# Two-layer trunk: RWKV mixer, top-k sparse attention, gated FFNs, adaptive modulation

A Trainium2 kernel in Tile, and a series of changes to it. Each change is traced through the code, then its result is given.

The kernel runs 1024 tokens of width 1024 through an RWKV mixer layer and a sparse attention layer, each followed by an FFN, in two halves of 512 tokens. The `rwkv_w_rkv` projections run on TensorE with operands split into F32R high and low parts, and their results go to DRAM tiles such as `bkd` and `vad`. The `core` block then works through 16 chunks of 64 tokens, two heads to a 128-partition tile: `load_chunk` fetches operands by DMA, `pre_chunk` builds masked products and centred values, and `chain_chunk` solves for the updates and carries the state `s_cur`. The buffers `ct`, `ttp` and `uv` exist twice and alternate by `c % 2`. Tile derives the semaphores from the accesses to each tile, and tiles of one tag share the slots that `bufs` gives.

## The inputs

The reference program's inputs, by name, type and shape:

~~~text
x: float32 [1, 1024, 1024]
c: float32 [1, 1024]
ada_w: float32 [2, 1024, 6144]
ada_b: float32 [2, 6144]
ln_g: float32 [2, 2, 1024]
ln_b: float32 [2, 2, 1024]
ffn_w_in: float32 [2, 1024, 5632]
ffn_w_out: float32 [2, 2816, 1024]
rwkv_mu: float32 [1, 6, 1024]
rwkv_w_rkv: float32 [1, 3, 1024, 1024]
rwkv_w0: float32 [1, 1024]
rwkv_w1: float32 [1, 1024, 64]
rwkv_w2: float32 [1, 64, 1024]
rwkv_a0: float32 [1, 1024]
rwkv_a1: float32 [1, 1024, 64]
rwkv_a2: float32 [1, 64, 1024]
rwkv_v0: float32 [0, 1024]
rwkv_v1: float32 [0, 1024, 32]
rwkv_v2: float32 [0, 32, 1024]
rwkv_g1: float32 [1, 1024, 160]
rwkv_g2: float32 [1, 160, 1024]
rwkv_k_k: float32 [1, 1024]
rwkv_k_a: float32 [1, 1024]
rwkv_r_k: float32 [1, 16, 64]
rwkv_lnx_g: float32 [1, 1024]
rwkv_lnx_b: float32 [1, 1024]
rwkv_w_out: float32 [1, 1024, 1024]
dsa_w_in: float32 [1, 1024, 1736]
dsa_kv_norm: float32 [1, 128]
dsa_w_uk: float32 [1, 16, 64, 128]
dsa_w_uv: float32 [1, 16, 128, 64]
dsa_w_out: float32 [1, 1024, 1024]
rel_bias: float32 [32, 16]
~~~

## The kernel

This version passes the check below. Parts that the changes do not touch are left out, as marked.

~~~python
import math
from contextlib import ExitStack
import numpy as np
import concourse.bass as bass
import concourse.tile as tile
from concourse import mybir
from concourse._compat import with_exitstack
F32 = mybir.dt.float32
F32R = mybir.dt.float32r
BF16 = mybir.dt.bfloat16
I32 = mybir.dt.int32
I16 = mybir.dt.int16
AF = mybir.ActivationFunctionType
OP = mybir.AluOpType
AX = mybir.AxisListType
PSUM = bass.MemoryType.PSUM
P = 128
T = 1024
D = 1024
KT = D // P
HN = 512
NTT = HN // P
FH = 2816
FT = FH // P
LAG = 2
KAPPA = math.exp(-0.5)
ALPHA = 4.0 ** 0.25
LN_EPS = 1e-5
GN_EPS = 64e-5
RMS_EPS = 1e-6
NEG = -1.0e30
LOWEST = -3.0e38
TOPK = 256
C_ID, C_CEN, C_M, C_M64, C_RST, C_CS, C_CN, C_BLK, C_E4 = 0, 128, 192, 448, 512, 576, 704, 832, 960
C_ALL = 961
def constants():
    a = np.zeros((P, C_ALL), np.float32)
    p = np.arange(P)
    a[:, C_ID:C_ID + P] = np.eye(P)
    a[:, C_CEN:C_CEN + 64] = (p[:, None] % 64 == np.arange(64)[None, :]) - 1 / 64.0
    s, t = p % 64, np.arange(64)
    for e in range(2):
        krow = (p // 64) != e
        a[:, C_M + e * 64:C_M + e * 64 + 64] = (s[:, None] < t[None, :]) & krow[:, None]
        a[:, C_M + 128 + e * 64:C_M + 192 + e * 64] = s[:, None] <= t[None, :]
    a[:, C_M64:C_M64 + 64] = s[:, None] > t[None, :]
    a[:, C_RST:C_RST + 64] = (t != 0)[None, :]
    a[:, C_CS:C_CS + P] = np.where(p[None, :] <= p[:, None], 0.0, LOWEST)
    a[:, C_CN:C_CN + P] = np.where(p[None, :] <= p[:, None], 0.0, NEG)
    a[:, C_BLK:C_BLK + P] = p[:, None] // 64 == p[None, :] // 64
    a[0:P:32, C_E4] = 1.0
    oh = np.zeros((32, 384), np.float32)
    for i in range(384):
        n = 255 - i
        if 0 <= n <= 127:
            if n < 16:
                bk = n
            else:
                bk = min(31, 16 + int(np.float32(np.log(np.float32(n / 16.0))) / math.log(8.0) * 16))
            oh[bk, i] += 1.0
            oh[31, i] -= 1.0
    return a, oh
def dap(ap, off, dims):
    return bass.AP(tensor=ap.tensor, offset=ap.offset + off, ap=[list(d) for d in dims])
@with_exitstack
def trunk(ctx, tc, a, out):
    nc = tc.nc
    S = ctx.enter_context
    def pool(st, name, bufs=1, space=None):
        kw = {} if space is None else {"space": space}
        return st.enter_context(tc.tile_pool(name=name, bufs=bufs, reuse_waits="tile", **kw))
    cp = pool(ctx, "const")
    wp = pool(ctx, "w")
    cur = []
    def banks(st, name, **bufs):
        cur.append((pool(st, name, space=PSUM), bufs))
        st.callback(cur.pop)
    def psx(tag):
        p, bufs = cur[-1]
        return p.tile([P, 512], F32, tag=tag, bufs=bufs[tag], name="ps" + tag)
# ... lines 81 to 83 left out
    V = nc.vector
    A = nc.scalar
    G = nc.gpsimd
    dma = nc.sync.dma_start
    def act(o, i, f=AF.Identity, **kw):
        return A.activation(o, i, f, **kw)
    lastv = [None]
    def sub(eng, lo, x, hi):
        i = eng.tensor_tensor(lo, x, hi.bitcast(F32), op=OP.subtract)
        if eng is V:
            lastv[0] = i
    def hilo(hi, lo, x, eng=G):
        V.tensor_scalar(hi, x, 1.0, None, op0=OP.mult)
        sub(eng, lo, x, hi)
    def gmul(o, x, y):
        G.tensor_tensor(o, x, y, op=OP.mult)
    cst = cp.tile([P, C_ALL], F32, name="cst")
    dma(cst, a["cst"])
    ident = cst[:, C_ID:C_ID + P]
    e4 = cst[:, C_E4:C_E4 + 1]
    NV1, NV2 = 104, 112
    vf = cp.tile([P, NV1 + NV2 + 48], F32, name="vf")
    modf = cp.tile([P, 2, 48], F32, name="modf")
    sa = ExitStack()
    banks(sa, "psA", t=2, u=1, g=2, l=3)
    with ExitStack() as st:
        p0 = pool(st, "p0")
        r1 = p0.tile([P, P], F32, name="r1")
        r2 = p0.tile([P, P], F32, name="r2")
        r3 = p0.tile([P, P], F32, name="r3")
# ... lines 114 to 126 left out
        c8 = p0.tile([8, P], F32, name="c8")
        dma(c8, dap(a["c"], 0, [[P, 8], [1, P]]))
        s8 = p0.tile([8, P], F32, name="s8")
# ... lines 130 to 136 left out
        csr = cp.tile([P, 8, 32], F32, name="csr")
# ... lines 138 to 143 left out
    ommu = cp.tile([P, 48], F32, name="ommu")
    V.tensor_scalar(ommu, mu, -1.0, 1.0, op0=OP.mult, op1=OP.add)
    omka = cp.tile([P, 8], F32, name="omka")
    V.tensor_scalar(omka, kav, -1.0, 1.0, op0=OP.mult, op1=OP.add)
    ones = cp.tile([P, 1], F32, name="ones")
    V.memset(ones, 1.0)
    mhalf = cp.tile([P, 8], F32, name="mhalf")
    V.memset(mhalf, -0.5)
    gne = cp.tile([P, 1], F32, name="gne")
    V.memset(gne, GN_EPS)
    blk = cst[:, C_BLK:C_BLK + P]
    low = [V, V, G]
    def wst():
        return wp.tile([P, 1024], F32, tag="wst", bufs=3, name="wst")
    def split(st, n=1024, step=512):
        hi, lo = [], []
        for c in range(0, n, step):
            m = min(step, n - c)
            h_ = wp.tile([P, 512], F32R, tag="whi", bufs=6, name="whi")
            l_ = wp.tile([P, 512], F32R, tag="wlo", bufs=6, name="wlo")
            A.copy(h_[:, :m], st[:, c:c + m])
            sub(low[0], l_[:, :m], st[:, c:c + m], h_[:, :m])
            low.append(low.pop(0))
            hi.append(h_)
            lo.append(l_)
        return hi, lo
    def wcols(w, off, ld, ncol=P):
        st = wst()
        dma(st[:, :KT * ncol].rearrange("p (k n) -> p k n", n=ncol), dap(w, off, [[ld, P], [P * ld, KT], [1, ncol]]))
        kp = 512 // ncol
        hi, lo = split(st, KT * ncol, kp * ncol)
        v = lambda t: [t[k // kp][:, k % kp * ncol:k % kp * ncol + ncol] for k in range(KT)]
        return v(hi), v(lo)
    def wrows(w, k0, nk, col, ld, perm=False):
        st = wst()
        st3 = st[:, :nk * 512].rearrange("p (k n) -> p k n", n=512)
        if perm:
            for b in range(2):
                dma(st3[64 * b:64 * b + 64], dap(w, (k0 + b) * P * ld + col, [[ld, 64], [64 * ld, 2], [1, 512]]))
        else:
            dma(st3, dap(w, k0 * P * ld + col, [[ld, P], [P * ld, nk], [1, 512]]))
        hi, lo = split(st, nk * 512)
        return hi, lo
    def mm3(o, lh, ll, rh, rl, first, last):
        mm(o, lh, rh, start=first, stop=False)
        mm(o, lh, rl, start=False, stop=False)
        mm(o, ll, rh, start=False, stop=last)
    bank = ["g"]
    def proj_fm(w, off, ld, xhi, xlo, ncol=P, c=slice(0, 512)):
        wh, wl = wcols(w, off, ld, ncol)
        o = psx(bank[0])
        for k in range(KT):
            mm3(o[:ncol, c], wh[k], wl[k], xhi[k][:, c], xlo[k][:, c], k == 0, k == KT - 1)
        return o
    modd = [tc.dram_tile([48, P], F32, name=f"modd{l}") for l in range(2)]
    def ada(l, j0, j1, stage, tmp):
        for j in range(j0, j1):
            o = psx("l")
            for k2 in range(4):
# ... lines 203 to 205 left out
                for i in range(2):
                    k = 2 * k2 + i
                    q = 32 * (k % 4)
                    mm(o[q:q + 32, :], csr[:, k, :], st[:, i * 512:i * 512 + 512], start=k < 4, stop=k >= 4,
                       skip_group_check=True)
                if k2 < 3:
                    yield
            pm = tmp()
            A.copy(pm, o)
            mp = pst()
            for i in range(4):
                mm(mp[:, i:i + 1], pm[:, i * P:(i + 1) * P], e4, start=i == 0, stop=True, skip_group_check=True)
            V.tensor_tensor(modf[:, l, j * 4:j * 4 + 4], mp[:, 0:4], adb[l][:, j * 4:j * 4 + 4], op=OP.add)
            yield
    def take(gen, n=1000):
        for _ in range(n):
            if next(gen, gen) is gen:
                return
    es = [slice(0, 64), slice(64, 128)]
    def weave(ga, na, gb, nb):
        ia = ib = 0
        while ga or gb:
            if ga and (not gb or ia * nb <= ib * na):
                ia += 1
                ga = None if next(ga, ga) is ga else ga
            else:
                ib += 1
                gb = None if next(gb, gb) is gb else gb
    def ada_v(l, j, stage, tmp):
# ... lines 235 to 246 left out
        for i in range(4):
            mm(mp[:, i:i + 1], acc[:, i * P:(i + 1) * P], ones, start=i == 0, stop=True, skip_group_check=True)
        V.tensor_tensor(modf[:, l, j * 4:j * 4 + 4], mp[:, 0:4], adb[l][:, j * 4:j * 4 + 4], op=OP.add)
    def ada_done(l, tmp):
        pt = pst()
        nc.tensor.transpose(pt[:48, :P], modf[:, l, :], ident)
        r = tmp()[:48, :P]
        V.tensor_copy(r, pt[:48, :P])
        dma(modd[l], r)
    hsc = cp.tile([P, 4, 8], F32, name="hsc")
    hbi = cp.tile([P, 4, 8], F32, name="hbi")
    def hin_vec(l, s):
        i = 2 * l + s
        sh = modf[:, l, 24 * s:24 * s + 8]
        sc = modf[:, l, 24 * s + 8:24 * s + 16]
        if i == 0:
            V.tensor_scalar(hsc[:, 0, :], sc, 1.0, None, op0=OP.add)
            V.tensor_copy(hbi[:, 0, :], sh)
        else:
            pl, p_s = (i - 1) // 2, (i - 1) % 2
            V.scalar_tensor_tensor(hsc[:, i, :], sc, 1.0, lng(pl, p_s), op0=OP.add, op1=OP.mult)
            V.scalar_tensor_tensor(hbi[:, i, :], sc, 1.0, lnb(pl, p_s), op0=OP.add, op1=OP.mult)
            V.tensor_tensor(hbi[:, i, :], hbi[:, i, :], sh, op=OP.add)
    BW = 384
    bsd = tc.dram_tile([16, P * (BW + 1)], F32, name="bsd")
    def bias_table():
        st = wst()
        rb_, oh_, gr = st[0:32, 0:16], st[0:32, 128:512], st[0:16, 512:896]
        dma(rb_, a["rel_bias"])
        dma(oh_, a["onehot"])
        o = pst()
        mm(o[:16, 0:BW], rb_, oh_, start=True, stop=True)
        V.tensor_copy(gr, o[:16, 0:BW])
        dma(bsd.rearrange("h (q i) -> h q i", i=BW + 1)[:, :, 0:BW], gr[:, None, :].to_broadcast([16, P, BW]))
    with ExitStack() as st:
        ta = pool(st, "ada0")
        take(ada(0, 0, 4, lambda: ta.tile([P, D], F32, tag="ast", bufs=12, name="ast"),
                 lambda: ta.tile([P, 512], F32, tag="pm", bufs=2, name="pm")))
    hin_vec(0, 0)
    zd = [[tc.dram_tile([HN, D], F32, name=f"z{i}_{h}") for h in range(2)] for i in range(3)]
    bkd = [tc.dram_tile([P, KT, 2, HN], F32, name=f"bkd{h}") for h in range(2)]
    vad = [tc.dram_tile([P, 3, KT, HN], F32, name=f"var{h}") for h in range(2)]
    nsd = [tc.dram_tile([KT, P, HN], F32, name=f"nsd{h}") for h in range(2)]
    tsd = [tc.dram_tile([128, 64, 64], F32, name=f"tsd{h}") for h in range(2)]
# ... lines 291 to 297 left out
    f1 = cp.tile([P, KT, 16], F32, name="f1")
    f2 = cp.tile([P, KT, 16], F32, name="f2")
    hcar = cp.tile([P, KT], F32, name="hcar")
    def ptile(p1, tag="tmp", bufs=7):
        return p1.tile([P, HN], F32, tag=tag, bufs=bufs, name=tag)
    def mixer(hf, p1, h):
        def mix(m, ft):
            t = ptile(p1)
            act(t, h[ft][:, 1:513], scale=ommu[:, m * 8 + ft:m * 8 + ft + 1])
            V.scalar_tensor_tensor(t, h[ft][:, 0:512], mu[:, m * 8 + ft:m * 8 + ft + 1], t, op0=OP.mult, op1=OP.add)
            return t
        return mix
    def rwkv_head(hf, p1, res):
        h = [p1.tile([P, 513], F32, tag="h", bufs=8, name="h") for _ in range(KT)]
# ... lines 312 to 336 left out
        lr = lambda: p1.tile([P, 1024], F32, tag="lr", bufs=2, name="lr")
# ... lines 338 to 342 left out
        gb_ = p1.tile([P, KT, 32], F32, tag="lr2", name="lr2")
        dma(gb_, dap(a["rwkv_g1"], 128, [[160, P], [160 * P, KT], [1, 32]]))
        pa, pg, pg2 = psx("l"), psx("l"), psx("l")
        for ft in range(KT):
            f, l = ft == 0, ft == KT - 1
            xw, xa, xg = mix(3, ft), mix(4, ft), mix(5, ft)
            mm(pa[0:64, :], wa[:, ft, 0:64], xw, start=f, stop=l, skip_group_check=True)
            mm(pa[64:128, :], wa[:, ft, 64:128], xa, start=f, stop=l, skip_group_check=True)
            mm(pg, ga[:, ft, :], xg, start=f, stop=l)
            mm(pg2[:32, :], gb_[:, ft, :], xg, start=f, stop=l)
# ... lines 353 to 355 left out
        act(tw[0:64, :], pa[0:64, :], AF.Tanh)
        A.copy(tw[64:128, :], pa[64:128, :])
        for src, r0, n in ((pg, 0, 128), (pg2, 128, 32)):
            t = ptile(p1)
            act(t[:n, :], src[:n, :], AF.Sigmoid)
            dma(sgd[hf][r0:r0 + n, :], t[:n, :])
        w2 = lr()
        dma(w2[0:64, :], a["rwkv_w2"][0])
# ... lines 364 to 366 left out
    def rwkv_proj(hf, p1, head, between):
# ... lines 368 to 370 left out
        def mix2(m):
            hi, lo = [], []
            for ft in range(KT):
                t = mix(m, ft)
                hi.append(p1.tile([P, HN], F32R, tag="xs", bufs=20, name="xs"))
                lo.append(p1.tile([P, HN], F32R, tag="xs", bufs=20, name="xs"))
                hilo(hi[ft], lo[ft], t, V if ft % 3 == 2 else G)
            return hi, lo
        dd, av = [], []
        rstb = cst[:, None, C_RST:C_RST + 64].to_broadcast([P, 8, 64])
        rst = tmp("rst", 1)
        V.tensor_copy(rst.rearrange("p (c t) -> p c t", t=64), rstb)
        def low_rank_out():
            for ft in range(KT):
                o = psg()
                mm(o, w2[0:64, ft * P:(ft + 1) * P], tw[0:64, :], start=True, stop=True)
                sg = tmp()
                act(sg, o, AF.Sigmoid, bias=w0[:, ft:ft + 1])
                o = psg()
                mm(o, w2[64:128, ft * P:(ft + 1) * P], tw[64:128, :], start=True, stop=True)
                av.append(p1.tile([P, HN], F32, tag="ak", bufs=16, name="av"))
                act(av[ft], o, AF.Sigmoid, bias=a0[:, ft:ft + 1])
# ... lines 393 to 395 left out
                d = p1.tile([P, 8, 65], F32, tag="d", bufs=8, name="d")
# ... lines 397 to 399 left out
        def spill(arr, t):
            if arr in "bk":
                for e in range(2):
                    dma(bkd[hf][64 * e:64 * e + 64, spill.ft, "bk".index(arr) ^ e, :], t[64 * e:64 * e + 64, :])
            else:
                dma(vad[hf][:, "var".index(arr), spill.ft, :], t)
        v3 = lambda t: t.rearrange("p (c t) -> p c t", t=64)
        xh, xl = mix2(1)
        low_rank_out()
        kt, rn = [], []
        def k_rest(ft):
# ... lines 411 to 414 left out
            em = p1.tile([P, 8, 65], F32, tag="em", bufs=2, name="em")
# ... lines 416 to 433 left out
            for e in range(2):
                r0 = 64 * e
                o = pst()
                for c in range(8):
                    mm(o[r0:r0 + 64, c * 64:c * 64 + 64], at[r0:r0 + 64, c * 64:c * 64 + 64],
                       bt[r0:r0 + 64, c * 64:c * 64 + 64], start=c == 0, stop=True, skip_group_check=True)
                V.tensor_tensor(v3(en)[r0:r0 + 64], v3(o)[r0:r0 + 64],
                                cst[r0:r0 + 64, None, C_M64:C_M64 + 64].to_broadcast([64, 8, 64]), op=OP.mult)
            dma(nsd[hf][ft], en)
        for ft in range(KT):
            o = proj_fm(a["rwkv_w_rkv"], D * D + ft * P, D, xh, xl)
            kt.append(p1.tile([P, HN], F32, tag="ak", bufs=16, name="kt"))
            A.copy(kt[ft], o)
            sq = tmp()
            act(sq, o, AF.Square, scale=kkv[:, ft:ft + 1])
            o = psu()
            mm(o, blk, sq, start=True, stop=True)
            rn.append(tmp())
            V.tensor_scalar(rn[ft], o, 1e-24, None, op0=OP.max)
# ... lines 453 to 458 left out
        for ft in range(KT):
            o = proj_fm(a["rwkv_w_rkv"], 2 * D * D + ft * P, D, xh, xl)
            vt = tmp("sp", 4)
            A.copy(vt, o)
            spill.ft = ft
            spill("v", vt)
        xh, xl = mix2(0)
        for ft in range(KT):
            spill.ft = ft
            vt = tmp()
            dma(vt, vad[hf][:, 0, ft, :])
            o = proj_fm(a["rwkv_w_rkv"], ft * P, D, xh, xl)
            rt = tmp("sp", 4)
# ... lines 472 to 475 left out
            o = psu()
            mm(o, blk, rk, start=True, stop=True)
            V.tensor_tensor(vt, vt, o, op=OP.mult)
            for e in range(2):
# ... lines 480 to 482 left out
    def tinv_dve(hf, tp):
        for b in range(2):
            n_ = tp.tile([P, 32, 32], F32, tag="tn", name="tn")
            x_ = tp.tile([P, 32, 32], F32, tag="tx", name="tx")
# ... lines 487 to 490 left out
            for s in range(31):
                m = 31 - s
                t_ = tp.tile([P, 256], F32, tag="tt", bufs=1, name="tt")
# ... lines 494 to 500 left out
            xt = tp.tile([P, 32, 32], F32, tag="tn", name="tn")
# ... lines 502 to 504 left out
    def tinv_merge(hf, g, tp):
        n1, t1, t2 = (tp.tile([P, 8, 32], F32, tag=f"m{i}", name=f"m{i}") for i in range(3))
# ... lines 507 to 512 left out
        for lh in (n1, t1):
            r_ = tp.tile([P, 8, 32], F32, tag="mr", bufs=2, name="mr")
            for q in range(4):
                o = pst()
                for u in range(8):
                    mm(o[qs[q], u * 32:u * 32 + 32], lh[qs[q], u, :], t2[qs[q], u, :], start=True, stop=True)
                A.copy(r_[qs[q]].rearrange("p a b -> p (a b)"), o[qs[q], :256])
            t2 = r_
        for q in range(4):
            dma(dap(tsd[hf], (g * 32 + q * 8) * 4096 + 32, [[64, 32], [4096, 8], [1, 32]]), r_[qs[q]])
    with ExitStack() as st:
        zp = pool(st, "zp")
        zz = zp.tile([P, 1024], F32, name="zz")
        V.memset(zz, 0.0)
        for hf in range(2):
            dma(dap(tsd[hf], 32 * 64, [[4096, P], [64, 32], [1, 32]]), zz.rearrange("p (a b) -> p a b", b=32))
    with ExitStack() as st:
        tpA = pool(st, "tinvA")
        p1 = pool(st, "proj")
        heads = [[], []]
        hg = [rwkv_head(hf, p1, heads[hf]) for hf in range(2)]
# ... lines 534 to 536 left out
        def between0(i):
            if i == 0:
                bias_table()
            if i < 8:
                take(ad, 2)
            if 8 <= i < 16:
                take(hg[1], 1)
# ... lines 544 to 565 left out
    banks(sb, "psB", t=2, u=2, g=2, o=2)
    gbp = pool(ctx, "gb")
    def ln_tiles(l, s, big):
        g = gbp.tile([P, D], F32, tag="G", name="G")
        dma(g, dap(modd[l], (24 * s + 16) * P, [[0, P], [1, D]]))
        if 2 * l + s == 0:
            return g, None, None
        i = 2 * l + s - 1
        lg, lb = big(), big()
        dma(lg, dap(a["ln_g"], i * D, [[0, P], [1, D]]))
        dma(lb, dap(a["ln_b"], i * D, [[0, P], [1, D]]))
        V.tensor_scalar(lg, lg, ALPHA, None, op0=OP.mult)
        V.tensor_scalar(lb, lb, ALPHA, None, op0=OP.mult)
        return g, lg, lb
    def resid(l, s, hf, tt, lnt, r=None):
        held = r is not None
        if not held:
            r = rz.tile([P, D], F32, tag="R", bufs=2 if l + s == 0 else 4, name="R")
# ... lines 584 to 593 left out
    def evac_y(r, o, n, lnt, tp):
        t = tp()
        V.scalar_tensor_tensor(t, lnt[0][:, n * 512:n * 512 + 512], 1.0, o, op0=OP.add, op1=OP.mult)
        V.tensor_tensor(r[:, n * 512:n * 512 + 512], r[:, n * 512:n * 512 + 512], t, op=OP.add)
    def layernorm(l, s, hf, tt, r, tp):
        st6 = tp.tile([P, 2, 6], F32, tag="st6", bufs=2, name="st6")
        for n in range(2):
            V.bn_stats(st6[:, n, :], r[:, n * 512:n * 512 + 512])
        mv = tp.tile([P, 4], F32, tag="mv", bufs=2, name="mv")
# ... lines 603 to 617 left out
    def out_pair(w, l, s, hf, q, xh, xl, c, lnt, rr, tp, bk, perm=False):
        c = [slice(c + i * P, c + i * P + P) for i in range(2)]
        for n in range(2):
# ... lines 621 to 628 left out
            for i in range(2):
                evac_y(rr[2 * q + i], o[i], n, lnt, lambda: tp.tile([P, 512], F32, tag="yt", bufs=2, name="yt"))
        for i in range(2):
            layernorm(l, s, hf, 2 * q + i, rr[2 * q + i], tp)
        yield
    with ExitStack() as st:
        p2 = pool(st, "core")
        rz = p2
        ct = [(p2.tile([P, KT, 2, 64], F32, name=f"ctbk{i}"), p2.tile([P, KT, 2, 64], F32, name=f"ctv{i}"),
               p2.tile([P, 2, KT, 2, 64], F32, name=f"ctar{i}")) for i in range(2)]
        ttp = [p2.tile([P, KT, 2, 64], F32, name=f"ttp{i}") for i in range(2)]
        uv = [p2.tile([P, 2, KT, 64], F32, name=f"uv{i}") for i in range(2)]
        wv = [p2.tile([P, KT, 64], F32, name=f"wv{i}") for i in range(2)]
        for i in range(2):
            V.memset(ct[i][2][64:128, :, :, 0, :], 0.0)
            V.memset(ct[i][2][0:64, :, :, 1, :], 0.0)
            G.memset(ct[i][1], 0.0)
            G.memset(ttp[i], 0.0)
            G.memset(uv[i], 0.0)
        s_cur = p2.tile([P, KT, 64], F32, tag="S", bufs=2, name="S")
        V.memset(s_cur, 0.0)
        mask2 = cst[:, None, C_M:C_M + 256].to_broadcast([P, 2, 256])
        def load_chunk(hf, c):
            (cbk, cv, car), tt_ = ct[c % 2], ttp[c % 2]
            t = slice(c * 64, c * 64 + 64)
            fl = lambda v: v.rearrange("p a f t -> p (a f) t")
            dma(fl(cbk), fl(bkd[hf][:, :, :, t]))
            for e in range(2):
                dma(cv[64 * e:64 * e + 64, :, 1 - e, :], vad[hf][64 * e:64 * e + 64, 0, :, t])
                dma(fl(car[64 * e:64 * e + 64, :, :, e, :]), fl(vad[hf][64 * e:64 * e + 64, 1:3, :, t]))
            for e in range(2):
                dma(tt_[64 * e:64 * e + 64, :, e, :], dap(tsd[hf], (c * 16 + e) * 4096, [[64, 64], [2 * 4096, KT], [1, 64]]))
        def pre_chunk(hf, c):
            (cbk, cv, car), w_ = ct[c % 2], uv[c % 2]
            g1 = []
            for p in range(0, KT, 2):
                o = psg()
                for i in range(2):
                    for e in range(2):
                        mm(o.rearrange("p (i x e t) -> p i x e t", i=2, x=2, e=2)[:, i, :, e, :],
                           cbk[:, p + i].rearrange("p a t -> p (a t)"), car[:, :, p + i, e, :], start=True, stop=True)
                g = p2.tile([P, 2, 256], F32, tag="g1", bufs=8, name="g1")
                V.tensor_tensor(g, o.rearrange("p (a x) -> p a x", x=256), mask2, op=OP.mult)
                g1.append(g)
            bk = []
            for p in range(0, KT, 4):
                o = pst()
                for i in range(4):
                    nc.tensor.transpose(o[:, i * P:i * P + P], cbk[:, p + i].rearrange("p a t -> p (a t)"), ident)
                b = p2.tile([P, 4, 2, 64], F32, tag="bk", bufs=4, name="bk")
                A.copy(b.rearrange("p a e j -> p (a e j)"), o)
                bk.append(b)
            o = pst()
            for p in range(KT):
                mm(o[:, p * 64:p * 64 + 64], cv[:, p].rearrange("p e t -> p (e t)"), cst[:, C_CEN:C_CEN + 64], start=True, stop=True)
            A.copy(wv[c % 2].rearrange("p a i -> p (a i)"), o)
            for e in range(2):
                r0 = 64 * (1 - e)
                G.tensor_copy(w_[r0:r0 + 64, e], wv[c % 2][r0:r0 + 64])
            return g1, bk
        def chain_chunk(hf, c, g1, bk, yq, state):
            (cbk, cv, car), tt_, w_ = ct[c % 2], ttp[c % 2], uv[c % 2]
            s_cur = state[0]
            col = lambda p: slice(p * 64, p * 64 + 64)
            sk = dict(skip_group_check=True)
            z = psu()
            for p in range(KT):
                mm(z[:, col(p)], g1[p // 2][:, p % 2, 0:P], wv[c % 2][:, p, :], start=p == 0, stop=False, **sk)
            for p in range(KT):
                mm(z[:, col(p)], car[:, 0, p].rearrange("p e t -> p (e t)"), s_cur[:, p, :], start=False, stop=p == KT - 1, **sk)
            zs = p2.tile([P, KT, 64], F32, tag="zs", bufs=2, name="zs")
            V.tensor_copy(zs.rearrange("p a i -> p (a i)"), z)
            o = psu()
            for p in range(KT):
                mm(o[:, col(p)], tt_[:, p].rearrange("p e t -> p (e t)"), zs[:, p, :], start=True, stop=True)
            V.tensor_copy(w_[0:64, 0].rearrange("p a i -> p (a i)"), o[0:64, :])
            A.copy(w_[64:128, 1].rearrange("p a i -> p (a i)"), o[64:128, :])
            gc = hf * 8 + c
            if gc < 15:
                o = psu()
                for p in range(KT):
                    for e in range(2):
                        mm(o[64 * e:64 * e + 64, col(p)], bk[p // 4][:, p % 4, e, :], w_[:, e, p, :], start=True, stop=True)
                s_new = p2.tile([P, KT, 64], F32, tag="S", bufs=2, name="S")
                fac = p2.tile([P, KT], F32, tag="fac", bufs=2, name="fac")
                G.tensor_tensor(fac, f1[:, :, gc], f2[:, :, gc + 1], op=OP.mult)
                V.tensor_tensor(s_new.rearrange("p a i -> p (a i)"), o, s_cur.rearrange("p a i -> p (a i)"), op=OP.add)
                V.tensor_tensor(s_new, s_new, fac[:, :, None].to_broadcast([P, KT, 64]), op=OP.mult)
                state[0] = s_new
            o = psg()
            for p in range(KT):
                mm(o[:, col(p)], car[:, 1, p].rearrange("p e t -> p (e t)"), s_cur[:, p, :], start=p == 0, stop=False, **sk)
            for p in range(KT):
                for e in range(2):
                    mm(o[64 * e:64 * e + 64, col(p)], g1[p // 2][:, p % 2, P + 64 * e:P + 64 * e + 64], w_[:, e, p, :], start=False,
                       stop=p == KT - 1, **sk)
            return o, yq[:, :, c % 4 * 64:c % 4 * 64 + 64]
        def norm(o, y3):
            sq = p2.tile([P, KT, 64], F32, tag="sq", bufs=1, name="sq")
            act(sq.rearrange("p a i -> p (a i)"), o, AF.Square)
            rv = p2.tile([P, KT], F32, tag="rv", bufs=2, name="rv")
# ... lines 730 to 732 left out
            yn = p2.tile([P, KT, 64], F32, tag="yn", bufs=1, name="yn")
            V.tensor_tensor(yn, o.rearrange("p (a i) -> p a i", i=64), rv[:, :, None].to_broadcast([P, KT, 64]), op=OP.mult)
            o = pst()
            for pp in range(KT // 2):
                nc.tensor.transpose(o[:, pp * P:pp * P + P], yn[:, 2 * pp:2 * pp + 2, :].rearrange("p a i -> p (a i)"), ident)
            A.copy(y3, o.rearrange("p (a t) -> p a t", t=64))
        def post_q(hf, q, yq, oh, ol):
            t0 = q * 256
            sg = p2.tile([P, 256], F32, tag="sg", bufs=2, name="sg")
            sg2 = p2.tile([32, 256], F32, tag="sg2", bufs=1, name="sg2")
# ... lines 743 to 748 left out
            for ft in range(KT):
                if ft % 2 == 0:
                    bo = p2.tile([P, 2, 256], F32, tag="bo", bufs=3, name="bo")
                    dma(bo, bod[hf][:, ft:ft + 2, t0:t0 + 256])
                o = psx("o")[:, 0:256]
                mm(o, g2[:, ft * P:ft * P + P], sg, start=True, stop=False)
                mm(o, g2b[0:32, ft * P:ft * P + P], sg2, start=False, stop=True)
                r2 = p2.tile([P, 256], F32, tag="r2", bufs=2, name="r2")
                V.scalar_tensor_tensor(r2, yq[:, ft, :], lxg[:, ft:ft + 1], bo[:, ft % 2, :], op0=OP.mult, op1=OP.add)
                V.scalar_tensor_tensor(r2, r2, lxb[:, ft:ft + 1], o, op0=OP.add, op1=OP.mult)
                oh.append(p2.tile([P, 256], F32R, tag="oq", bufs=16, name="oq"))
                ol.append(p2.tile([P, 256], F32R, tag="oq", bufs=16, name="oq"))
                A.copy(oh[ft], r2)
                V.tensor_tensor(ol[ft], r2, oh[ft].bitcast(F32), op=OP.subtract)
                if ft % 2 == 1:
                    yield
        def tail(hf, q, yq):
            oh, ol = [], []
            yield from post_q(hf, q, yq, oh, ol)
            if q == 0:
                lnt[hf] = ln_tiles(0, 0, None)
            rr = {2 * q + i: resid(0, 0, hf, 2 * q + i, lnt[hf]) for i in range(2)}
            yield from out_pair(a["rwkv_w_out"], 0, 0, hf, q, oh, ol, 0, lnt[hf], rr, p2, ("oo", "oo"), True)
        lnt = {}
        state = [s_cur]
        bg = []
        def back(n=1):
            for _ in range(n):
                while bg and next(bg[0], bg) is bg:
                    bg.pop(0)
# ... lines 779 to 783 left out
        for gc in range(17):
# ... lines 785 to 787 left out
            if gc < 16:
                if c % 4 == 0:
                    yqs[gc // 4] = p2.tile([P, KT, 256], F32, tag="yq", bufs=2, name="yq")
# ... lines 791 to 800 left out
            if 1 <= gc < 5:
                tinv_merge(1, gc - 1, p2)
            back(4)
        back(100)
    sb.close()
    banks(ctx, "psC", t=2, u=2, g=3, x=1)
    bank[0] = "u"
    rz = pool(ctx, "rz")
    hp = pool(ctx, "hin")
    bp = pool(ctx, "big")
    def hint():
        return hp.tile([P, HN], F32R, tag="hin", bufs=16, name="hin")
    def big():
        return bp.tile([P, D], F32, tag="z4", bufs=8, name="z4")
    def hin_prep(i, hf, zt=None):
# ... lines 816 to 821 left out
        for ft in range(KT):
# ... lines 823 to 825 left out
            t = bp.tile([P, HN], F32, tag="hf32", bufs=2, name="hf32")
# ... lines 827 to 832 left out
    def hin_pair(i, q, zt, hi, lo):
        for f0 in range(0, KT, 2):
            pt = pst()
            for f in range(2):
                for j in range(2):
                    nc.tensor.transpose(pt[:, (2 * f + j) * P:(2 * f + j + 1) * P], zt[2 * q + j][:, (f0 + f) * P:(f0 + f + 1) * P], ident)
            for f in range(2):
                ft, c, o = f0 + f, slice(q * 256, q * 256 + 256), pt[:, f * 256:f * 256 + 256]
                t = bp.tile([P, HN], F32, tag="hf32", bufs=2, name="hf32")[:, 0:256]
                act(hi[ft][:, c], o, scale=hsc[:, i, ft:ft + 1], bias=hbi[:, i, ft:ft + 1])
                V.tensor_scalar(t, o, hsc[:, i, ft:ft + 1], hbi[:, i, ft:ft + 1], op0=OP.mult, op1=OP.add)
                V.tensor_tensor(lo[ft][:, c], t, hi[ft][:, c].bitcast(F32), op=OP.subtract)
    FG = ((0, 8), (8, 15), (15, 22))
    NPAIR = 5
    def ffn(l, hfs, zt=None, step=lambda gate: None, x=None):
        with ExitStack() as st:
            tp = pool(st, f"ffn{l}{hfs[0]}")
            yt = lambda: tp.tile([P, 512], F32, tag="yt", bufs=2, name="yt")
            win, wo = a["ffn_w_in"], a["ffn_w_out"]
# ... lines 852 to 855 left out
            def gate_up(j, c, h_, l_):
                og = proj_fm(win, bi + j * P, 2 * FH, *x, c=c)
                sl = tp.tile([P, HN], F32, tag="sl", bufs=2, name="sl")
                act(sl[:, c], og[:, c], AF.Silu)
                ou = proj_fm(win, bi + FH + j * P, 2 * FH, *x, c=c)
                V.tensor_tensor(sl[:, c], sl[:, c], ou[:, c], op=OP.mult)
                hilo(h_[:, c], l_[:, c], sl[:, c], V)
            for hf in hfs:
                for g, (j0, j1) in enumerate(FG):
                    hh, hl = [], []
                    hid = lambda: tp.tile([P, HN], F32R, tag="hid", bufs=16, name="hid")
# ... lines 867 to 919 left out
    LDW = 1736
    win = a["dsa_w_in"]
    qd = [tc.dram_tile([KT, P, HN], F32, name=f"qd{h}") for h in range(2)]
    rcd = [tc.dram_tile([KT, 8, P], F32, name=f"rcd{h}") for h in range(2)]
    kw = ExitStack()
    with kw:
        ak = pool(kw, "attkeep")
        ckvh = ak.tile([P, 8, P], F32R, name="ckvh")
        ckvl = ak.tile([P, 8, P], F32R, name="ckvl")
        ckh = ak.tile([P, T], F32R, name="ckh")
        ckl = ak.tile([P, T], F32R, name="ckl")
        msk = {}
        for b in range(2, 8):
            msk[b] = ak.tile([P, (b + 1) * P], F32, name=f"sc{b}")
        msk[0] = cst[:, C_CN:C_CN + P]
        msk[1] = ak.tile([P, 256], F32, name="mk1")
        V.memset(msk[1][:, 0:128], 0.0)
        V.tensor_copy(msk[1][:, 128:256], cst[:, C_CN:C_CN + P])
        EV = (9, 3)
        def dsa_proj(hf, tp, kih, kil, kvn, step):
            xh, xl = hin_prep(2, hf)
            dt = lambda: tp.tile([P, HN], F32, tag="dt", bufs=3, name="dt")
            sl_ = slice(hf * HN, hf * HN + HN)
            o = proj_fm(win, 1664, LDW, xh, xl, 72)
            t = dt()
            A.copy(t[0:64, :], o[0:64, :])
            dma(t[64:128, :], t[0:64, :])
            A.copy(kih[:, sl_], t)
            V.tensor_tensor(kil[:, sl_], t, kih[:, sl_].bitcast(F32), op=OP.subtract)
            wt = tp.tile([P, HN], F32, tag="wt", name="wt")
# ... lines 950 to 953 left out
            wix = tp.tile([P, 32], F32, tag="wix", bufs=2, name="wix")
            V.tensor_copy(wix, pt[:, 0:32])
            qi = []
            for i in range(4):
                o = proj_fm(win, 1152 + i * P, LDW, xh, xl)
                h_ = tp.tile([P, HN], F32R, tag="qi", bufs=8, name="qi")
                l_ = tp.tile([P, HN], F32R, tag="qi", bufs=8, name="qi")
                A.copy(h_, o)
                V.tensor_tensor(l_, o, h_.bitcast(F32), op=OP.subtract)
                qi.append((h_, l_))
            def latent():
                o = proj_fm(win, 1024, LDW, xh, xl)
                raw = dt()
                A.copy(raw, o)
                pt = pst()
                for tt in range(NTT):
                    nc.tensor.transpose(pt[:, tt * P:tt * P + P], raw[:, tt * P:tt * P + P], ident)
                st_ = tp.tile([P, 12], F32, tag="rms", bufs=2, name="rms")
                jk = tp.tile([P, P], F32, tag="jk", bufs=2, name="jk")
# ... lines 973 to 980 left out
                vh = ckvh.rearrange("p a c -> p (a c)")[:, sl_]
                A.copy(vh, ckv)
                V.tensor_tensor(ckvl.rearrange("p a c -> p (a c)")[:, sl_], ckv, vh.bitcast(F32), op=OP.subtract)
                pt = pst()
                for tt in range(NTT):
                    nc.tensor.transpose(pt[:, tt * P:tt * P + P], ckv[:, tt * P:tt * P + P], ident)
                A.copy(ckh[:, sl_], pt)
                V.tensor_tensor(ckl[:, sl_], pt, ckh[:, sl_].bitcast(F32), op=OP.subtract)
            def query(ft):
                o = proj_fm(win, ft * P, LDW, xh, xl)
                t = dt()
                A.copy(t, o)
                dma(qd[hf][ft], t)
                step(t)
# ... lines 995 to 997 left out
            for b in range(hf * 4, hf * 4 + 4):
# ... lines 999 to 1003 left out
                for h in range(8):
                    if h % EV[hf] == EV[hf] - 1 and left:
                        query(left.pop(0))
                    r0 = 64 * (h % 2)
                    qh, ql = (q[r0:r0 + 64, tl] for q in qi[h // 2])
                    wcol = wix[:, (b - hf * 4) * 8 + h:(b - hf * 4) * 8 + h + 1]
                    for s0, s1 in zip(cut, cut[1:]):
                        o = psg()
                        mm3(o[:, :s1 - s0], qh, ql, kih[r0:r0 + 64, s0:s1], kil[r0:r0 + 64, s0:s1], True, True)
                        rl = tp.tile([P, 512], F32, tag="rl", bufs=3, name="rl")
# ... lines 1014 to 1026 left out
        def topk(hf):
            bl = [b for b in range(hf * 4, hf * 4 + 4) if b >= 2]
            n = len(bl)
            key, fl, cd, gi = (ak.tile([P, n], I32, tag=f"{nm}{hf}", name=nm) for nm in ("key", "fl", "cd", "gi"))
            ct_ = ak.tile([P, n], F32, tag=f"ct{hf}", name="ct_")
# ... lines 1032 to 1048 left out
            def count(src):
                for i, b in enumerate(bl):
                    w = (b + 1) * P
                    V.tensor_scalar(jb[:, :w], src[i], cf[:, i:i + 1], 0.0, op0=OP.is_ge, op1=OP.add, accum_out=ct_[:, i:i + 1])
# ... lines 1053 to 1085 left out
            yield
        def hook(gen, per=1, first=True):
            if first:
                next(gen)
            def step(gate):
                with tc.issue_after(lastv[0].ins):
                    take(gen, per)
            return step
        def attention(hf):
            with ExitStack() as st:
# ... lines 1096 to 1098 left out
                def load_q(p):
                    q = tp.tile([P, HN], F32, tag="at", bufs=1, name="at")
                    dma(q, qd[hf][p])
                    qh = tp.tile([P, HN], F32R, tag="qh", bufs=2, name="qh")
                    ql = tp.tile([P, HN], F32R, tag="ql", bufs=2, name="ql")
                    hilo(qh, ql, q)
                    return qh, ql
                def finish(p, rb, oT):
                    rbf = rb.rearrange("p a b -> p (a b)")
                    V.tensor_tensor(rbf, rbf, oT, op=OP.mult)
                    oh.append(hint())
                    ol.append(hint())
                    hilo(oh[p], ol[p], rbf)
                q_, end = load_q(0), None
                for p in range(KT):
                    qh, ql = q_
                    uk = tp.tile([P, P], F32, tag="uk", bufs=1, name="uk")
                    dma(uk, dap(a["dsa_w_uk"], p * P * P, [[P, P], [1, P]]))
                    ukh = tp.tile([P, P], F32R, tag="ukh", bufs=2, name="ukh")
                    ukl = tp.tile([P, P], F32R, tag="ukl", bufs=2, name="ukl")
                    A.copy(ukh, uk)
                    V.tensor_tensor(ukl, uk, ukh.bitcast(F32), op=OP.subtract)
                    uvw = tp.tile([P, 2, 64], F32, tag="uvw", bufs=2, name="uvw")
                    dma(uvw, dap(a["dsa_w_uv"], 2 * p * P * 64, [[64, P], [P * 64, 2], [1, 64]]))
                    bias = tp.tile([P, 2, 256], F32, tag="bias", bufs=2, name="bias")
                    dma(bias, dap(bsd, 2 * p * P * (BW + 1) + 127, [[BW, P], [P * (BW + 1), 2], [1, 256]]))
                    sm = tp.tile([P, 16], F32, tag="sm", bufs=2, name="sm")
                    for e in range(2):
# ... lines 1127 to 1131 left out
                        lh = tp.tile([P, HN], F32R, tag="lh", bufs=2, name="lh")
                        ll = tp.tile([P, HN], F32R, tag="ll", bufs=2, name="ll")
# ... lines 1134 to 1136 left out
                        for bi in range(4):
# ... lines 1138 to 1141 left out
                            mb = tp.tile([P, 256], F32, tag="mb", bufs=3, name="mb")
                            G.tensor_tensor(mb[:, 256 - w:], msk[b][:, n - w:n], bias[:, e, 256 - w:], op=OP.add)
                            lg = big()
                            mx = tp.tile([P, 4], F32, tag="mx", bufs=8, name="mx")
# ... lines 1146 to 1163 left out
                        for s in range(nb[3]):
# ... lines 1165 to 1168 left out
                            ph = tp.tile([P, 512], F32R, tag="ph", bufs=2, name="ph")
                            pl = tp.tile([P, 512], F32R, tag="pl", bufs=2, name="pl")
# ... lines 1171 to 1182 left out
                        ols = tp.tile([P, HN], F32, tag="ols", bufs=1, name="ols")
# ... lines 1184 to 1188 left out
                    rc = tp.tile([8, P], F32, tag="rc", bufs=1, name="rc")
                    V.tensor_copy(rc, pt[:8, :P])
                    dma(rcd[hf][p], rc)
                    rb = tp.tile([P, 4, P], F32, tag="rb", name="rb")
# ... lines 1193 to 1203 left out
        with ExitStack() as st:
            tp = pool(st, "dsaproj")
            kvn = tp.tile([P, P], F32, name="kvn")
            dma(kvn, dap(a["dsa_kv_norm"], 0, [[0, P], [1, P]]))
            kih = tp.tile([P, T], F32R, name="kih")
            kil = tp.tile([P, T], F32R, name="kil")
# ... lines 1210 to 1225 left out
_INS = ['x', 'c', 'ada_w', 'ada_b', 'ln_g', 'ln_b', 'ffn_w_in', 'ffn_w_out', 'rwkv_mu', 'rwkv_w_rkv', 'rwkv_w0', 'rwkv_w1',
        'rwkv_w2', 'rwkv_a0', 'rwkv_a1', 'rwkv_a2', 'rwkv_g1', 'rwkv_g2', 'rwkv_k_k', 'rwkv_k_a', 'rwkv_r_k', 'rwkv_lnx_g',
        'rwkv_lnx_b', 'rwkv_w_out', 'dsa_w_in', 'dsa_kv_norm', 'dsa_w_uk', 'dsa_w_uv', 'dsa_w_out', 'rel_bias']
def kernel(**inputs):
# ... lines 1230 to 1238 left out
    for name, v in arrays.items():
        named[f"in_{name}_dram"] = v
        args[name] = nc.dram_tensor(f"in_{name}_dram", v.shape, mybir.dt.from_np(v.dtype), kind="ExternalInput").ap()
    out = nc.dram_tensor("out_0_dram", (1, T, D), F32, kind="ExternalOutput").ap()
# ... lines 1243 to 1247 left out
~~~

## The check

Each version is built for the chip and then run in the instruction-level simulator with its race detector on. The run must end, and the outputs must be finite and agree with the reference within bounds. A version can fail by a data race (a PSUM bank conflict among them), a semaphore race, a deadlock, NaN or inf, wrong values, a read of memory that it has not written, or a refusal by the build. The simulator fills memory that was never written with NaN and refuses most reads of bytes that still belong to an earlier tile. Tile gives a tile its slot at its first write; tiles of one tag take their slots in the order in which the code first writes them, while other ready work may be reordered; a deadlock over slots is found when the kernel is built.

## Change 1, to the kernel above

~~~diff
--- before.py
+++ after.py
@@ -31,13 +31,13 @@
 NEG = -1.0e30
 LOWEST = -3.0e38
 TOPK = 256
-C_ID, C_CEN, C_M, C_M64, C_RST, C_CS, C_CN, C_BLK, C_E4 = 0, 128, 192, 448, 512, 576, 704, 832, 960
-C_ALL = 961
+C_ID, C_CEN, C_M, C_M64, C_RST, C_CS, C_CN, C_BLK, C_E4 = 0, 128, 256, 512, 576, 640, 768, 896, 1024
+C_ALL = 1025
 def constants():
     a = np.zeros((P, C_ALL), np.float32)
     p = np.arange(P)
     a[:, C_ID:C_ID + P] = np.eye(P)
-    a[:, C_CEN:C_CEN + 64] = (p[:, None] % 64 == np.arange(64)[None, :]) - 1 / 64.0
+    a[:, C_CEN:C_CEN + P] = np.eye(P) - (p[:, None] // 64 == p[None, :] // 64) / 64.0
     s, t = p % 64, np.arange(64)
     for e in range(2):
         krow = (p // 64) != e
@@ -634,15 +634,13 @@
     with ExitStack() as st:
         p2 = pool(st, "core")
         rz = p2
-        ct = [(p2.tile([P, KT, 2, 64], F32, name=f"ctbk{i}"), p2.tile([P, KT, 2, 64], F32, name=f"ctv{i}"),
+        ct = [(p2.tile([P, KT, 2, 64], F32, name=f"ctbk{i}"), p2.tile([P, KT, 64], F32, name=f"ctv{i}"),
                p2.tile([P, 2, KT, 2, 64], F32, name=f"ctar{i}")) for i in range(2)]
         ttp = [p2.tile([P, KT, 2, 64], F32, name=f"ttp{i}") for i in range(2)]
         uv = [p2.tile([P, 2, KT, 64], F32, name=f"uv{i}") for i in range(2)]
-        wv = [p2.tile([P, KT, 64], F32, name=f"wv{i}") for i in range(2)]
         for i in range(2):
             V.memset(ct[i][2][64:128, :, :, 0, :], 0.0)
             V.memset(ct[i][2][0:64, :, :, 1, :], 0.0)
-            G.memset(ct[i][1], 0.0)
             G.memset(ttp[i], 0.0)
             G.memset(uv[i], 0.0)
         s_cur = p2.tile([P, KT, 64], F32, tag="S", bufs=2, name="S")
@@ -653,8 +651,8 @@
             t = slice(c * 64, c * 64 + 64)
             fl = lambda v: v.rearrange("p a f t -> p (a f) t")
             dma(fl(cbk), fl(bkd[hf][:, :, :, t]))
+            dma(cv, vad[hf][:, 0, :, t])
             for e in range(2):
-                dma(cv[64 * e:64 * e + 64, :, 1 - e, :], vad[hf][64 * e:64 * e + 64, 0, :, t])
                 dma(fl(car[64 * e:64 * e + 64, :, :, e, :]), fl(vad[hf][64 * e:64 * e + 64, 1:3, :, t]))
             for e in range(2):
                 dma(tt_[64 * e:64 * e + 64, :, e, :], dap(tsd[hf], (c * 16 + e) * 4096, [[64, 64], [2 * 4096, KT], [1, 64]]))
@@ -680,11 +678,13 @@
                 bk.append(b)
             o = pst()
             for p in range(KT):
-                mm(o[:, p * 64:p * 64 + 64], cv[:, p].rearrange("p e t -> p (e t)"), cst[:, C_CEN:C_CEN + 64], start=True, stop=True)
-            A.copy(wv[c % 2].rearrange("p a i -> p (a i)"), o)
+                for e in range(2):
+                    r0 = 64 * (1 - e)
+                    mm(o[r0:r0 + 64, p * 64:p * 64 + 64], cv[:, p, :], cst[:, C_CEN + 64 * e:C_CEN + 64 * e + 64],
+                       start=True, stop=True)
             for e in range(2):
                 r0 = 64 * (1 - e)
-                G.tensor_copy(w_[r0:r0 + 64, e], wv[c % 2][r0:r0 + 64])
+                A.copy(w_[r0:r0 + 64, e].rearrange("p a i -> p (a i)"), o[r0:r0 + 64, :])
             return g1, bk
         def chain_chunk(hf, c, g1, bk, yq, state):
             (cbk, cv, car), tt_, w_ = ct[c % 2], ttp[c % 2], uv[c % 2]
@@ -693,14 +693,17 @@
             sk = dict(skip_group_check=True)
             z = psu()
             for p in range(KT):
-                mm(z[:, col(p)], g1[p // 2][:, p % 2, 0:P], wv[c % 2][:, p, :], start=p == 0, stop=False, **sk)
+                for e in range(2):
+                    mm(z[64 * e:64 * e + 64, col(p)], g1[p // 2][:, p % 2, 64 * e:64 * e + 64], w_[:, e, p, :], start=p == 0, stop=False, **sk)
             for p in range(KT):
-                mm(z[:, col(p)], car[:, 0, p].rearrange("p e t -> p (e t)"), s_cur[:, p, :], start=False, stop=p == KT - 1, **sk)
+                for e in range(2):
+                    mm(z[64 * e:64 * e + 64, col(p)], car[:, 0, p, e, :], s_cur[:, p, :], start=False, stop=p == KT - 1, **sk)
             zs = p2.tile([P, KT, 64], F32, tag="zs", bufs=2, name="zs")
             V.tensor_copy(zs.rearrange("p a i -> p (a i)"), z)
             o = psu()
             for p in range(KT):
-                mm(o[:, col(p)], tt_[:, p].rearrange("p e t -> p (e t)"), zs[:, p, :], start=True, stop=True)
+                for e in range(2):
+                    mm(o[64 * e:64 * e + 64, col(p)], tt_[:, p, e, :], zs[:, p, :], start=True, stop=True)
             V.tensor_copy(w_[0:64, 0].rearrange("p a i -> p (a i)"), o[0:64, :])
             A.copy(w_[64:128, 1].rearrange("p a i -> p (a i)"), o[64:128, :])
             gc = hf * 8 + c
@@ -717,7 +720,8 @@
                 state[0] = s_new
             o = psg()
             for p in range(KT):
-                mm(o[:, col(p)], car[:, 1, p].rearrange("p e t -> p (e t)"), s_cur[:, p, :], start=p == 0, stop=False, **sk)
+                for e in range(2):
+                    mm(o[64 * e:64 * e + 64, col(p)], car[:, 1, p, e, :], s_cur[:, p, :], start=p == 0, stop=False, **sk)
             for p in range(KT):
                 for e in range(2):
                     mm(o[64 * e:64 * e + 64, col(p)], g1[p // 2][:, p % 2, P + 64 * e:P + 64 * e + 64], w_[:, e, p, :], start=False,
~~~

The change stores `ctv` without its zero halves, widens the `C_CEN` block to 128 columns, removes `wv`, and splits several matmuls of `pre_chunk` and `chain_chunk` by head. Two things are to be checked: whether the rows of `w_[:, e]` outside the centred values add nothing to `z`, and whether each half's `start=p == 0` leaves the other half's partial sums in the bank intact.

`w_[:, e]` gets centred values in the 64 rows from `64 * (1 - e)`. Its other rows, 64e to 64e+63, hold zeros from `G.memset(uv[i], 0.0)` or the finite values that `chain_chunk` left two chunks earlier. Against them stand rows of `g1` in columns `64 * e:64 * e + 64`, which `mask2` zeroed through `krow = (p // 64) != e`, so they add exactly 0 to `z`. The centred values are sound: `dma(cv, vad[hf][:, 0, :, t])` writes all 128 × 8 × 64 elements, and column block e of the new matrix is nonzero only on rows 64e to 64e+63.

At `p == 0` the `e = 0` matmul starts rows 0-63 and the `e = 1` matmul rows 64-127. The Trainium skill's page "PSUM — Partial Sum Buffer" states that a starting matmul clears written-bits of the bank only in the quadrants it writes, and leaves data. Quadrants 0-1 and 2-3 are therefore independent; columns of `p` 1 to 7 find clear bits and overwrite, and later matmuls add. The `psg()` output follows this order. The `tt_` and centring matmuls accumulate nothing.

Verdict: it passes the check.

Result: the version passed the check.

## Change 2, on top of change 1

~~~diff
--- before.py
+++ after.py
@@ -37,7 +37,7 @@
     a = np.zeros((P, C_ALL), np.float32)
     p = np.arange(P)
     a[:, C_ID:C_ID + P] = np.eye(P)
-    a[:, C_CEN:C_CEN + P] = np.eye(P) - (p[:, None] // 64 == p[None, :] // 64) / 64.0
+    a[:, C_CEN:C_CEN + 64] = (p[:, None] % 64 == np.arange(64)[None, :]) - 1 / 64.0
     s, t = p % 64, np.arange(64)
     for e in range(2):
         krow = (p // 64) != e
~~~

The change fills only the first 64 columns at `C_CEN`, with one centring pattern repeated over both partition halves, and leaves the offsets and the matmuls as they are. Two things are to be checked: whether columns `C_CEN + 64` to `C_CEN + 128` hold the centring for `e = 1`, and whether the `e = 0` matmul in `pre_chunk` takes values of one head only from `cv`.

`constants` begins with `np.zeros((P, C_ALL), np.float32)` and now fills columns 128 to 191 at `C_CEN`. The next block, `C_M`, starts at 256, so columns 192 to 255 stay zero. The `e = 1` matmul of `pre_chunk` reads `cst[:, C_CEN + 64 * e:C_CEN + 64 * e + 64]`, exactly those columns, and writes zeros to `o[0:64, :]`. `w_[0:64, 1]` is then zero. With `s_cur` set to zero at the start, `z[64:128]`, the solved rows `w_[64:128, 1]`, the state rows 64-127 and the output rows 64-127 are all zero in every chunk. The recurrence of the second head of each of the 8 pairs contributes nothing.

For `e = 0` the stationary operand is `cv[:, p, :]`, which in the version it starts from holds the first head on partitions 0-63 and the second on 64-127, with no zero half. The pattern `(p % 64 == n) - 1/64` is nonzero on both, so `o[64:128, :]` gets the sum of both heads' centred values. All 16 heads are wrong, with finite numbers.

Verdict: it gives wrong values.

Result: the version gave wrong values.

~~~text
output 0 (1, 1024, 1024): relative error 1.219e+00 (under 2e-2 is asked for); farthest at (0, 876, 852): -3.26222825050354 for 4.458732604980469
~~~

## Change 3, on top of change 1

~~~diff
--- before.py
+++ after.py
@@ -31,8 +31,8 @@
 NEG = -1.0e30
 LOWEST = -3.0e38
 TOPK = 256
-C_ID, C_CEN, C_M, C_M64, C_RST, C_CS, C_CN, C_BLK, C_E4 = 0, 128, 256, 512, 576, 640, 768, 896, 1024
-C_ALL = 1025
+C_ID, C_CEN, C_M, C_M64, C_RST, C_CS, C_CN, C_BLK, C_E4 = 0, 128, 192, 448, 512, 576, 704, 832, 960
+C_ALL = 961
 def constants():
     a = np.zeros((P, C_ALL), np.float32)
     p = np.arange(P)
~~~

The change restores the earlier column offsets and `C_ALL = 961`, while `constants` still fills `P` columns at `C_CEN`. Two things are to be checked: whether the masks at `C_M` hold their intended values after all assignments in `constants`, and whether the columns that the `e = 1` matmul of `pre_chunk` reads at `C_CEN + 64` hold the centring matrix.

With `C_CEN = 128` and `P` columns, the centring assignment covers columns 128 to 255. `C_M = 192`, and the loop over `e` comes after it, writing 64 columns each at 192, 256, 320 and 384. The masks therefore overwrite the overlap and hold their intended values in columns 192 to 447; the later blocks, up to `C_E4 = 960`, do not overlap.

The overlap is columns 192 to 255, which is `C_CEN + 64` to `C_CEN + 127`. After the loop they hold the strict mask for `e = 0`: 1 where the partition is 64 or above and `s < t`, else 0. The `e = 1` matmul of `pre_chunk` reads them as its moving operand. Row t, column n of `o[0:64, ...]` becomes the sum of the second head's value features 0 to n-1, where feature n minus the head's mean is meant; column 0 is always 0. `A.copy` puts this into `w_[0:64, 1]`, which feeds `z`, the state update and the output. The `e = 0` columns, 128 to 191, stay right, but the second head of all 8 pairs computes with wrong values.

Verdict: it gives wrong values.

Result: the version gave wrong values.

~~~text
output 0 (1, 1024, 1024): relative error 1.241e+00 (under 2e-2 is asked for); farthest at (0, 277, 479): 4.471965789794922 for -3.3459458351135254
~~~

## Change 4, to the kernel above

~~~diff
--- before.py
+++ after.py
@@ -31,13 +31,13 @@
 NEG = -1.0e30
 LOWEST = -3.0e38
 TOPK = 256
-C_ID, C_CEN, C_M, C_M64, C_RST, C_CS, C_CN, C_BLK, C_E4 = 0, 128, 192, 448, 512, 576, 704, 832, 960
-C_ALL = 961
+C_ID, C_CEN, C_M, C_M64, C_RST, C_CS, C_CN, C_BLK, C_E4 = 0, 128, 256, 512, 576, 640, 768, 896, 1024
+C_ALL = 1025
 def constants():
     a = np.zeros((P, C_ALL), np.float32)
     p = np.arange(P)
     a[:, C_ID:C_ID + P] = np.eye(P)
-    a[:, C_CEN:C_CEN + 64] = (p[:, None] % 64 == np.arange(64)[None, :]) - 1 / 64.0
+    a[:, C_CEN:C_CEN + P] = np.eye(P) - (p[:, None] // 64 == p[None, :] // 64) / 64.0
     s, t = p % 64, np.arange(64)
     for e in range(2):
         krow = (p // 64) != e
@@ -66,8 +66,10 @@
 def trunk(ctx, tc, a, out):
     nc = tc.nc
     S = ctx.enter_context
-    def pool(st, name, bufs=1, space=None):
+    def pool(st, name, bufs=1, space=None, side=None):
         kw = {} if space is None else {"space": space}
+        if side:
+            kw["side"] = side
         return st.enter_context(tc.tile_pool(name=name, bufs=bufs, reuse_waits="tile", **kw))
     cp = pool(ctx, "const")
     wp = pool(ctx, "w")
~~~

The change widens the `C_CEN` block to a 128-column block-diagonal matrix, shifts the later offsets, and gives `pool` an optional `side` argument. Two things are to be checked: whether `cst[:, C_CEN:C_CEN + 64]`, as `pre_chunk` reads it, centres the values of both heads that `cv` holds, and whether every `pool` call shown reaches `tc.tile_pool` with the arguments it needs.

`load_chunk` puts the first head of a pair on partitions 0-63 of half 1 of `cv`, and the second on partitions 64-127 of half 0; the rest is zero from the memset. The single matmul per `p` in `pre_chunk` still reads `cst[:, C_CEN:C_CEN + 64]` for both halves. In `np.eye(P) - (p[:, None] // 64 == p[None, :] // 64) / 64.0`, rows 64-127 of columns 0-63 are zero: off the diagonal, and in the other block. Output rows 64-127 get the first head centred, but rows 0-63 multiply the second head by zeros.

So `wv[c % 2][0:64]` and `w_[0:64, 1]` are zero. `s_cur` starts at zero, and `z[64:128]`, the solved rows, the state rows and the output rows of that head then stay zero in all 16 chunks. The recurrence of eight of 16 heads is lost, with finite numbers.

For `pool`, no printed call gives `side`; it stays `None`, `if side:` is false, and `tc.tile_pool` receives the same arguments. The shifted offsets do not overlap and end at 1025.

Verdict: it gives wrong values.

Result: the version gave wrong values.

~~~text
output 0 (1, 1024, 1024): relative error 1.161e+00 (under 2e-2 is asked for); farthest at (0, 774, 988): -1.3956400156021118 for 6.555826663970947
~~~
